# A change to a kernel

A Trainium2 kernel in Tile. Each change is traced through the code before it is run; then its result is given, and at the end why.

## The inputs

From the reference program:

~~~python
D_MODEL = 2048
BATCH = 1
SEQ = 1024
DEPTH = 1
ATTN_HEAD_DIM = 64
ATTN_WIDTH = D_MODEL // 2
ATTN_HEADS = ATTN_WIDTH // ATTN_HEAD_DIM
ATTN_KV_HEADS = ATTN_HEADS // 4
ATTN_GROUP = ATTN_HEADS // ATTN_KV_HEADS
ATTN_KV_COLS = ATTN_KV_HEADS * ATTN_HEAD_DIM
WINDOW = 128
BLOCK = 128
HALO = -(-WINDOW // BLOCK)
N_BUCKETS = 32
MAX_DISTANCE = 128
RET_WIDTH = D_MODEL - ATTN_WIDTH
RET_HEADS = 8
RET_VAL_DIM = RET_WIDTH // RET_HEADS
RET_KEY_DIM = RET_VAL_DIM // 2
RET_QK_COLS = RET_HEADS * RET_KEY_DIM
CHUNK = 128
ROPE_BASE = 10000.0
MIX_WIDTH = ATTN_WIDTH + RET_WIDTH
SPLIT_SIZES = (ATTN_WIDTH, ATTN_KV_COLS, ATTN_KV_COLS, ATTN_WIDTH,
               RET_QK_COLS, RET_QK_COLS, RET_WIDTH, RET_WIDTH)
IN_WIDTH = sum(SPLIT_SIZES)
EPS = 1e-6
kernel_name = 'hymba_swa_retention_block'
_drawn_inputs = setup_inputs
def setup_inputs(seed: int = 0) -> dict:
    key = jax.random.key(seed)
    ks = jax.random.split(key, 12)
    f32 = jnp.float32
    x = jax.random.normal(ks[0], (BATCH, SEQ, D_MODEL), f32)
    norm_w = 1.0 + 0.02 * jax.random.normal(ks[1], (DEPTH, D_MODEL), f32)
    w_in = jax.random.normal(ks[2], (DEPTH, D_MODEL, IN_WIDTH), f32) * D_MODEL ** -0.5
    attn_sink = 0.5 * jax.random.normal(ks[3], (DEPTH, ATTN_HEADS), f32)
    rel_bias = 0.1 * jax.random.normal(ks[4], (N_BUCKETS, ATTN_HEADS), f32)
    attn_out_norm_w = 1.0 + 0.02 * jax.random.normal(ks[5], (DEPTH, ATTN_WIDTH), f32)
    scales = jnp.log(2.0 ** (5.0 + jnp.arange(RET_HEADS, dtype=f32)) - 1.0)
    ret_decay_fwd = scales[None] + 0.05 * jax.random.normal(ks[6], (DEPTH, RET_HEADS), f32)
    ret_decay_bwd = scales[None] + 0.05 * jax.random.normal(ks[7], (DEPTH, RET_HEADS), f32)
    ret_gn_w = 1.0 + 0.02 * jax.random.normal(ks[8], (DEPTH, RET_WIDTH), f32)
    w_out = jax.random.normal(ks[9], (DEPTH, MIX_WIDTH, D_MODEL), f32) * MIX_WIDTH ** -0.5
    final_norm_w = 1.0 + 0.02 * jax.random.normal(ks[10], (D_MODEL,), f32)
    return {'x': x, 'norm_w': norm_w, 'w_in': w_in, 'attn_sink': attn_sink,
            'rel_bias': rel_bias, 'attn_out_norm_w': attn_out_norm_w,
            'ret_decay_fwd': ret_decay_fwd, 'ret_decay_bwd': ret_decay_bwd,
            'ret_gn_w': ret_gn_w, 'w_out': w_out, 'final_norm_w': final_norm_w}
def setup_inputs(seed=0):
    import zlib
    import numpy as np
    out = dict(_drawn_inputs(seed))
    spreads = {}
    factors = {'attn_sink': 8.0, 'attn_out_norm_w': 7.398, 'ret_gn_w': 8.0, 'final_norm_w': 2.863}
    for name, (base, spread) in spreads.items():
        noise = np.random.default_rng([zlib.crc32(name.encode()), seed]).standard_normal(out[name].shape)
        drawn = base * np.exp(spread * noise) if base else spread * noise
        out[name] = __import__('jax').numpy.asarray(drawn.astype(out[name].dtype))
    for name, factor in factors.items():
        out[name] = (out[name] * factor).astype(out[name].dtype)
    return out
~~~

## The kernel

This version passes the check below. Parts that the changes do not touch are left out, as marked.

~~~python
from collections import deque
from contextlib import ExitStack
import concourse.bass as bass
import concourse.tile as tile
from concourse import mybir
from concourse._compat import with_exitstack
from concourse.masks import make_identity
F32 = mybir.dt.float32
F32R = mybir.dt.float32r
AF = mybir.ActivationFunctionType
ALU = mybir.AluOpType
PSUM = bass.MemoryType.PSUM
DRAM = bass.MemoryType.DRAM
S, D, E = 1024, 2048, 5632
NK = D // 128
NT = S // 128
EPS = 1e-6
ATT, RET = 0, 1024
NT2 = 6
# ... lines 20 to 29 stand in the diff
    V, A, G, T, SP = nc.vector, nc.scalar, nc.gpsimd, nc.tensor, nc.sync
    dram = ctx.enter_context(tc.tile_pool(name="dram", bufs=1, space=DRAM))
    gd = dram.tile([2048, S], F32, name="gd")
    md = dram.tile([2048, S], F32, name="md")
    mpd = dram.tile([8, 128, 2, S], F32, name="mpd")
    kd = dram.tile([256, S], F32, name="kd")
    vd = dram.tile([4, 128, 8, 64], F32, name="vd")
    br = dram.tile([16, 512], F32, name="br")
    bd = dram.tile([16, 128, 512], F32, name="bd")
    dd = dram.tile([8, 128, 128], F32, name="dd")
# ... lines 40 to 47 stand in the diff
    hp = ctx.enter_context(tc.tile_pool(name="h", bufs=1))
    wp = ctx.enter_context(tc.tile_pool(name="w", bufs=1))
    com = ctx.enter_context(tc.tile_pool(name="com", bufs=1))
# ... lines 51 to 57 stand in the diff
    nsink = cp.tile([128, 16], F32, name="nsink")
    sink = cp.tile([128, 16], F32, name="sink")
    kdec = cp.tile([128, 16], F32, name="kdec")
    cdec = cp.tile([128, 16], F32, name="cdec")
# ... lines 62 to 65 left out
    phase = [stp]
    def nm(p):
        cnt[0] += 1
        return f"{p}{cnt[0]}"
    pend, given, serial = deque(), {}, {}
    def out_of(pool, shape, dt, tag, bufs):
        n = given[tag] = given.get(tag, -1) + 1
        last = max((k for k, x in enumerate(pend) if x[2][0] == tag and x[2][1] <= n - bufs), default=-1)
        for _ in range(last + 1):
            pend.popleft()[1]()
        t = pool.tile(shape, dt, tag=tag, name=nm(tag + "_"), bufs=bufs)
        serial[t.name] = (tag, n)
        return t
    def store(dst, src, t, then=None, delay=7):
        def go():
            SP.dma_start(dst, src)
            if then is not None:
                then()
        pend.append((pt[0] + delay, go, serial[t.name]))
    def flush(everything=False):
        while pend and (everything or pend[0][0] <= pt[0]):
            pend.popleft()[1]()
    def t2(dt=F32):
        return out_of(com, [128, 512], dt, "t2", NT2)
    def et_(tag):
# ... lines 91 to 102 stand in the diff
        return ps.tile([128, 512], F32, tag=tag, name=nm("ps" + tag), bufs=bufs)
    def pS():
        return psum("ST", 3)
    def pT():
        return psum("ST", 3)
    def pO():
        return psum("O", 1)
    def pM():
        return [psum("Ma", 2), psum("Ma", 2), psum("Mb", 2), psum("Mb", 2)]
    def tt(eng, o, x, y, op):
        eng.tensor_tensor(o, x, y, op)
    def stt(eng, o, x, s, y, op0, op1):
        eng.scalar_tensor_tensor(o, x, s, y, op0, op1)
    def split(o_hi, o_lo, x, eng=None):
        A.copy(o_hi, x)
        tt(eng or V, o_lo, x, o_hi.bitcast(F32), ALU.subtract)
    def rsqrt_small(v, k, tag, bufs=1):
        y = small(k, tag + "y", bufs)
        t = small(k, tag + "t", bufs)
        tt(G, y, v, mhalf[:, :k], ALU.pow)
        newton(t, v, y)
        return y, t
# ... lines 125 to 128 left out
    def col_to_rows(col, dst):
        for h in range(2):
            p = pS()
            for i in range(4):
                c = 4 * h + i
                T.matmul(
                    p[:, 128 * i : 128 * i + 128],
                    col[:, c : c + 1].to_broadcast([128, 128]),
                    ident,
                    start=(i == 0),
                    stop=True,
                    skip_group_check=True,
# ... lines 141 to 162 stand in the diff
    def pump(queue, n):
        while queue and n > 0:
            g, wait = queue[0]
            if wait is not None:
                if callable(wait):
                    if not wait():
                        return
                elif step[0] < wait:
                    return
            try:
                r = next(g)
            except StopIteration:
                queue.popleft()
# ... lines 176 to 182 stand in the diff
        if pt[0] >= due[0]:
            due[0] = max(due[0], pt[0] - 1) + pace[0]
            pump(jobs, 1)
        pump(post, 1)
        if pt[0] >= adue[0]:
            adue[0] = max(adue[0], pt[0] - 1) + apace[0]
            pump(aux, 1)
    def drain(queue, until):
        while until not in done:
            if not queue:
                flush(True)
                if until is None or until in done:
                    return
            g, _ = queue[0]
            try:
                queue[0] = (g, next(g))
            except StopIteration:
                queue.popleft()
    xraw, xrest = {}, {}
    def t4():
        return out_of(stp, [128, 1024], F32, "t4", 5)
    def x_load(k):
        if k < NK:
            xraw[k] = t4()
            if k:
                SP.dma_start(xraw[k], a["xT"][k])
            else:
                for z in range(2):
# ... lines 211 to 217 stand in the diff
        if k < NK:
            r = xraw.pop(k)
            n = nw[:, k : k + 1]
            if k >= 14:
                for z in range(2):
                    for part in range(2):
                        xrest[k, part, z] = rt(F32R)
            for z in (0, 512) if k == 0 or k >= 14 else (0,):
                z1 = z + 512 if k == 0 or k >= 14 else 1024
                hi, lo, x = hx(k, 0, z, z1), hx(k, 1, z, z1), r[:, z:z1]
# ... lines 228 to 232 left out
    rb = []
# ... lines 234 to 237 left out
        SP.dma_start(sink, bass.AP(tensor=sb.tensor, offset=sb.offset, ap=[[0, 128], [1, 16]]))
# ... lines 239 to 266 left out
        tiles = {}
# ... lines 268 to 280 left out
        s2 = ssq.rearrange("p (t h) -> p t h", h=2)
# ... lines 282 to 285 left out
        for _ in range(7):
# ... lines 287 to 290 left out
        apace[0] = 2.7
        yield
    def decay():
# ... lines 294 to 306 left out
        u, z, z2, acc, lg = (small(24, n) for n in ("lu", "lz", "lz2", "lacc", "lg"))
# ... lines 308 to 342 left out
        for p in range(4):
            t = t2()
            o = t[:, 0:256]
            A.activation(o[:, 0:128], ab[:, 256:384], AF.Exp, scale=lg[:, 16 + p : 17 + p])
            A.activation(o[:, 128:256], ab[:, 384:512], AF.Exp, scale=lg[:, 20 + p : 21 + p])
# ... lines 348 to 390 stand in the diff
        for b, t in enumerate(tiles):
            et, hf = b // 2, b % 2
            stt(V, t, t, 0.125, rb[hf], ALU.mult, ALU.mult)
            store(kd[128 * et : 128 * et + 128, 512 * hf : 512 * hf + 512], t, t)
            yield
    def q_post(i, tiles):
        for b, t in enumerate(tiles):
            et, hf = b // 2, b % 2
            for part in range(2):
                x = t2(F32R)
                if part == 0:
                    A.copy(x, t)
                    hi = x
                else:
                    tt(V, x, t, hi.bitcast(F32), ALU.subtract)
                last = (lambda: done.add(("qa", i))) if b == 3 and part else None
                store(qsd[2 * i + et, part, :, 512 * hf : 512 * hf + 512], x.bitcast(F32), x, last)
            yield
    def rope_post(i, tiles):
        for b, t in enumerate(tiles):
            et, hf = b // 2, b % 2
# ... lines 412 to 429 stand in the diff
        att = phase[0]
        def k4(dt):
            return att.tile([128, 1024], dt, tag="k4", name=nm("k4_"), bufs=3)
        kh, kl, vs = k4(F32R), k4(F32R), k4(F32R)
        bias, qj, P, PT, st = {}, {}, {}, {}, {}
        def load_bias(h):
            bias[h] = att.tile([128, 384], F32, tag="bias", name=nm("bias"), bufs=3)
# ... lines 437 to 453 left out
        for hf in range(2):
# ... lines 455 to 532 left out
    def attn_sum(g):
        for kk in (2 * g, 2 * g + 1):
            for hf in range(2):
                sl = slice(512 * hf, 512 * hf + 512)
                x, y = t2(), t2()
                for part, z in ((0, x), (1, y)):
# ... lines 539 to 544 stand in the diff
                if kk:
                    A.activation(y, x, AF.Square)
                    tt(G, acc[0][:, sl], acc[0][:, sl], y, ALU.add)
                else:
# ... lines 549 to 554 stand in the diff
            T.matmul(
                p[:, 2 * t : 2 * t + 2], acc[0][:, 128 * t : 128 * t + 128], ones,
                start=(t == 0), stop=True, skip_group_check=True,
            )
        V.tensor_scalar(v, p[:, 0:16].rearrange("p (t z) -> p t z", z=2)[:, :, 0], 1.0 / 1024, EPS, ALU.mult, ALU.add)
        y, t = rsqrt_small(v, 8, "an")
        tt(V, y, y, t, ALU.mult)
        for _ in range(5):
# ... lines 563 to 568 left out
    def ret_job(p):
# ... lines 570 to 711 left out
            (),
            ((o_tr, 1, 1),),
        ):
# ... lines 715 to 754 stand in the diff
        if count[kind, i] == 4:
            done.add((kind, i))
    def evac(u, b, p, st):
        kind, i = STD[u]
        hf = b % 2
        d = t2()
        if kind in ("va", "vr"):
# ... lines 762 to 773 left out
            if kind == "vr":
                dst = vrd[i, :, 2 * b : 2 * b + 2, :]
                store(dst, d.rearrange("p (c e) -> p c e", c=2), d, lambda: one_more("vr", i))
        elif kind == "ka":
            (V.tensor_copy if b % 2 else A.copy)(d, p)
        else:
# ... lines 780 to 790 stand in the diff
    x_load(1)
    w_load(1)
    x_load(2)
    x_load(3)
    G.memset(ones, 1.0)
    A.copy(ones[:, 0:1], ones[:, 1:2])
    w_split(0)
    x_split(0)
    x_split(1)
# ... lines 800 to 809 stand in the diff
    def attention(g):
        yield ready(("qa", g), ("bias", g), "att")
        yield from attn_job(g)
# ... lines 813 to 818 stand in the diff
    for u, (kind, i) in enumerate(STD):
        if u == 2:
            drain(aux, "rows")
        banks = [pS(), pS(), pT(), pO()] if u in (2, 4) else pM()
        st = []
        last_u = u == NS - 1
        for pos in range(NK):
# ... lines 826 to 834 left out
            if u == U_ATT and pos == 0:
                drain(aux, "decay")
                flush(True)
                ph_ctx.close()
                phase[0] = ph_ctx.enter_context(tc.tile_pool(name="att", bufs=1, reuse_waits="tile"))
                acc[0] = phase[0].tile([128, 1024], F32, tag="acc", name="acc")
                done.add("att")
                for g in range(1, 4):
                    aux.append((bias_copies(g), None))
# ... lines 844 to 849 stand in the diff
                        c_split(r)
                for r in range(2 * pos - 4, 2 * pos - 2):
                    c_load(0, r)
            wh, wl = wsp[wi]
            first, last = pos == 0, pos == NK - 1
            for b in range(4):
                p = banks[b]
# ... lines 857 to 872 left out
                if last:
                    if u >= 1:
                        drain(aux, "rb")
                    evac(u, b, p, st)
                point()
            if kk == 1:
                del wsp[wi]
        if kind == "ka":
            post.append((k_post(st), None))
        elif kind == "qa":
# ... lines 883 to 1176 stand in the diff
    first = np.array([12, 16, 23, 32, 46, 64, 91])
    large = 8 + np.searchsorted(first, n, side="right")
    bucket = np.where(n < 8, n, large) + np.where(np.arange(512) > 255, 16, 0)
# ... lines 1180 to 1203 left out
def _layout(i):
# ... lines 1205 to 1208 left out
    qa, ka, va, ga, qr, kr, vr, gr = 0, 1024, 1280, 1536, 2560, 3072, 3584, 4608
    def columns(kind, n):
        if kind == "qk":
            return np.concatenate([w[:, qr + 128 * n : qr + 128 * n + 128], w[:, kr + 128 * n : kr + 128 * n + 128]], axis=1)
        c0 = {"qa": qa, "ka": ka, "va": va, "ga": ga, "vr": vr, "gr": gr}[kind] + 256 * n
        c = w[:, c0 : c0 + 256]
        return c[:, paired(256)] if kind == "ga" else c
# ... lines 1216 to 1234 stand in the diff
        "attn_sink": np.asarray(i["attn_sink"]),
        "rel_bias": np.asarray(i["rel_bias"]),
        "ret_decay_fwd": np.asarray(i["ret_decay_fwd"]),
        "ret_decay_bwd": np.asarray(i["ret_decay_bwd"]),
        "final_norm_w": np.asarray(i["final_norm_w"]),
# ... lines 1240 to 1257 left out
~~~

## The check

Each version is built for the chip and then run in the instruction-level simulator with its race detector on. The run must end, and the outputs must be finite and agree with the reference within bounds. A version can fail by a data race, a semaphore race, a deadlock, NaN or inf, wrong values, a read of memory that it has not written, or a refusal by the build. The simulator fills memory that was never written with NaN and refuses most reads of bytes that still belong to an earlier tile. Tile gives a tile its slot at its first write; tiles of one tag take their slots in the order in which the code first writes them, while other ready work may be reordered; a deadlock over slots is found when the kernel is built. The race detector takes semaphore waits and drains, with what follows from them, as order. Queue order serves between TensorE's matmuls and transposes, except in the row-tile case below; on another engine it does not order a compute instruction's write after an earlier compute instruction's read, whatever the distance. It also counts as data races, when nothing orders them, two engines on one PSUM bank and 32-partition quadrant, reads included; two matmuls from different row tiles of one tiling mode into one bank and quadrant; and two Pool instructions in which different Q7 cores both read or both write the same 16 partitions, the cores being counted from each operand's start partition. A wait on an engine's compute instruction covers its earlier compute instructions. Most reads of SBUF or PSUM bytes last written under another tensor's name are refused, padding included.

## Change 1, to the kernel above

~~~diff
--- before.py
+++ after.py
@@ -20,10 +20,17 @@
 STD = [("ka", 0), ("va", 0), ("qa", 0), ("qa", 1), ("qa", 2), ("qa", 3)]
 for _p in range(4):
     STD += [("qk", _p), ("vr", _p)]
-FAST = [("ga", _p) for _p in range(4)] + [("gr", _p) for _p in range(4)]
-U_ATT = 5
-NS, NF = len(STD), len(FAST)
+STD += [("ga", _p) for _p in range(4)] + [("gr", _p) for _p in range(4)]
+U_ATT, U_RET = 5, 15
+NS = len(STD)
 W_STD = 8 * NS
+W_OUT = [
+    (f, u, p, j)
+    for f in range(2)
+    for u in range(2)
+    for p in ((0, 1, 2, 3, 6, 4, 5) if f and u else (0, 1, 2, 3, 4, 6, 5))
+    for j in range(4)
+]
 @with_exitstack
 def hybrid_block(ctx: ExitStack, tc: tile.TileContext, a: dict, out: bass.AP):
     nc = tc.nc
@@ -40,8 +47,9 @@
     qdd = dram.tile([4, 128, 2, 128], F32, name="qdd")
     rbd = dram.tile([128, S], F32, name="rbd")
     qsd = dram.tile([8, 2, 128, S], F32, name="qsd")
-    cd = dram.tile([2, 28, 128, 512], F32, name="cd")
-    yd = dram.tile([NF, 4, 128, 512], F32, name="yd")
+    cd = dram.tile([2, 4, 4, 128, 512], F32, name="cd")
+    wd = dram.tile([2, 2, 4, 4, 128, 512], F32, name="wd")
+    yd = dram.tile([2, 16, 128, 512], F32, name="yd")
     rqk = dram.tile([4, 2, 128, S], F32, name="rqk")
     vrd = dram.tile([4, 128, 8, 256], F32, name="vrd")
     cp = ctx.enter_context(tc.tile_pool(name="const", bufs=1))
@@ -51,7 +59,9 @@
     ps = ctx.enter_context(tc.tile_pool(name="ps", bufs=1, space=PSUM))
     ph_ctx = ctx.enter_context(ExitStack())
     stp = ph_ctx.enter_context(tc.tile_pool(name="start", bufs=1))
-    hT = hp.tile([128, 28, 1024], F32R, name="hT")
+    def h4(n, dt=F32R):
+        return hp.tile([128, 4, 1024], dt, tag=f"h{n}", name=f"h{n}{'r' if dt == F32R else 'f'}", bufs=1)
+    H = [h4(n) for n in range(7)]
     ident = cp.tile([128, 128], F32, name="ident")
     nw = cp.tile([128, NK], F32, name="nw")
     ew = cp.tile([128, 16], F32, name="ew")
@@ -91,12 +101,12 @@
         return out_of(com, [128, 512], F32, tag, 2 if tag == "e12" else 1)
     def rt(dt):
         return wp.tile([128, 512], dt, tag="r", name=nm("r"), bufs=8)
+    wide = [None]
     def wpair(i):
-        return w_high(), w_low()
-    def w_high():
-        return wp.tile([128, 512], F32R, tag="wh", name=nm("wh"), bufs=3)
-    def w_low():
-        return wp.tile([128, 512], F32R, tag="wl", name=nm("wl"), bufs=4)
+        pool = wp if wide[0] is None or i % 2 else wide[0]
+        return tuple(pool.tile([128, 512], F32R, tag=t, name=nm(t), bufs=2) for t in ("wh", "wl"))
+    def wc_():
+        return out_of(com, [128, 512], F32, "wc", 3)
     def small(k, tag, bufs=1):
         return phase[0].tile([128, k], F32, tag=tag, name=nm(tag), bufs=bufs)
     def psum(tag, bufs):
@@ -141,22 +151,51 @@
                 )
             A.copy(dst[h], p)
     wraw, wsp = {}, {}
-    n_w = [W_STD]
+    n_w = W_STD + len(W_OUT)
     def w_src(i):
-        if i >= W_STD:
-            return a["w_out"][(i - W_STD) % 64]
-        u, j = divmod(i, 8)
-        return a["w_in"][8 * u + (j + 7) % 8 if u == NS - 1 else i]
+        if i < W_STD:
+            u, j = divmod(i, 8)
+            return a["w_in"][8 * u + (j + 7) % 8 if u == NS - 1 else i]
+        f, u, p, j = W_OUT[i - W_STD]
+        return wd[f, u, p - 2, j] if 2 <= p <= 5 else quarter(f, u, j, {0: 0, 1: 2, 6: 3}[p])
+    def quarter(f, u, j, q):
+        return a["w_out"][16 * (2 * u + q % 2) + 8 * f + j + 4 * (q // 2)]
     def w_load(i):
-        if i < n_w[0] and i not in wraw and i not in wsp:
+        if i < n_w and i not in wraw and i not in wsp:
             r = et_(("e11", "e21")[i % 2] if i < W_STD else ("e11", "e22", "e21", "e12")[i % 4])
             SP.dma_start(r, w_src(i))
             wraw[i] = r
     def w_split(i):
-        if i < n_w[0] and i not in wsp:
+        if i < n_w and i not in wsp:
             hi, lo = wpair(i)
-            split(hi, lo, wraw.pop(i), G if i < W_STD else V)
+            split(hi, lo, wraw.pop(i), V if i >= W_STD and W_OUT[i - W_STD][0] else G)
             wsp[i] = (hi, lo)
+    def w_combine(f, us, tile):
+        for u in us:
+            for j in range(4):
+                x, y = tile(), tile()
+                SP.dma_start(x, quarter(f, u, j, 1))
+                SP.dma_start(y, quarter(f, u, j, 0))
+                yield
+                yield
+                tt(V, y, x, y, ALU.subtract)
+                store(wd[f, u, 1, j], y, y)
+                z = tile()
+                SP.dma_start(z, quarter(f, u, j, 3))
+                yield
+                yield
+                tt(V, x, z, x, ALU.subtract)
+                store(wd[f, u, 2, j], x, x)
+                tt(V, z, z, y, ALU.subtract)
+                store(wd[f, u, 0, j], z, z)
+                yield
+                v = tile()
+                SP.dma_start(v, quarter(f, u, j, 2))
+                yield
+                yield
+                tt(V, v, v, z, ALU.subtract)
+                store(wd[f, u, 3, j], v, v)
+                yield
     jobs, aux, post = deque(), deque(), deque()
     step = [0]
     done = set()
@@ -176,7 +215,7 @@
                 continue
             queue[0] = (g, r)
             n -= 1
-    pt, due, pace, adue, apace = [0], [0], [3.1], [0], [2.0]
+    pt, due, pace, adue, apace = [0], [0], [3.4], [0], [2.0]
     def point():
         pt[0] += 1
         flush()
@@ -211,7 +250,7 @@
                     SP.dma_start(xraw[k][:, 512 * z : 512 * z + 512], a["xT"][k][:, 512 * z : 512 * z + 512])
     def hx(k, part, c0, c1):
         if k < 14:
-            return hT[:, 2 * k + part, c0:c1]
+            return H[k // 2][:, 2 * (k % 2) + part, c0:c1]
         z = c0 // 512
         return xrest[k, part, z][:, c0 - 512 * z : c1 - 512 * z]
     def x_split(k):
@@ -348,43 +387,6 @@
             store(qdd[p], o.rearrange("p (d i) -> p d i", d=2), t, (lambda: done.add("decay")) if p == 3 else None)
             if p % 2:
                 yield
-    def combine(ph):
-        loaded = {}
-        def load(j):
-            loaded[j] = [t4() for _ in range(2)]
-            for y in range(2):
-                SP.dma_start(loaded[j][y], a["xT"][8 * ph + 4 * y + j])
-        load(0)
-        yield
-        load(1)
-        yield
-        for j in range(4):
-            b = []
-            for y in range(2):
-                k = 8 * ph + 4 * y + j
-                for z in range(2):
-                    b.append(loaded[j][y][:, 512 * z : 512 * z + 512])
-                    stt(V, b[-1], b[-1], nw[:, k : k + 1], rb[z], ALU.mult, ALU.mult)
-                yield
-            b11, b12, b21, b22 = b
-            for p, x, y in ((0, b11, 0), (6, b22, 1), (1, b21, 1)):
-                store(cd[ph, 4 * p + j], x, loaded[j][y])
-            def less(p, x, y):
-                c = out_of(stp, [128, 512], F32, "crow", 8)
-                tt(V, c, x, y, ALU.subtract)
-                last = (lambda: done.add(("built", ph))) if (j, p) == (3, 5) else None
-                store(cd[ph, 4 * p + j], c, c, last)
-                return c
-            c1 = less(3, b12, b11)
-            yield
-            c2 = less(2, b22, c1)
-            yield
-            less(4, b22, b12)
-            yield
-            less(5, b21, c2)
-            if j + 2 < 4:
-                load(j + 2)
-            yield
     def k_post(tiles):
         while "rb" not in done:
             yield
@@ -412,18 +414,27 @@
             sl = slice(512 * hf, 512 * hf + 512)
             cs = et_("e22")
             SP.dma_start(cs, a["cos"][:, sl])
-            for _ in range(4):
+            for _ in range(3):
                 yield
             sh = t2()
             V.stream_shuffle(sh, t, [z ^ 1 for z in range(32)])
             tt(G, t, t, cs, ALU.mult)
+            for _ in range(4):
+                yield
             sn = et_("e22")
             SP.dma_start(sn, a["sin"][:, sl])
-            for _ in range(5):
+            for _ in range(6):
                 yield
             tt(V, sh, sh, sn, ALU.mult)
             tt(V, t, t, sh, ALU.add)
             store(rqk[i, et, :, sl], t, t, lambda: one_more("qk", i))
+            yield
+    def g_post(kind, i, tiles):
+        for b, t in enumerate(tiles):
+            et, hf = b // 2, b % 2
+            A.activation(t, t, AF.Silu)
+            c = (0 if kind == "ga" else 8) + 2 * i + et
+            store(gd[128 * c : 128 * c + 128, 512 * hf : 512 * hf + 512], t, t, lambda: one_more(kind, i))
             yield
     acc = [None]
     def attn_job(g):
@@ -539,6 +550,7 @@
                     SP.dma_start(z, mpd[kk, 64 * part : 64 * part + 64, :, sl].rearrange("d h t -> (d h) t"))
                 yield
                 yield
+                yield
                 tt(V, x, x, y, ALU.add)
                 last = (lambda: done.add(("sum", g))) if kk % 2 and hf else None
                 store(md[128 * kk : 128 * kk + 128, sl], x, x, last)
@@ -549,6 +561,8 @@
                     A.activation(acc[0][:, sl], x, AF.Square)
                 yield
     def attn_norm():
+        for _ in range(5):
+            yield
         v = small(8, "anv")
         p = pS()
         for t in range(8):
@@ -715,40 +729,49 @@
             for f, *args in todo:
                 f(*args)
             yield
-    omix = {}
-    def orow(r, part):
-        return hT[:, r, 512 * part : 512 * part + 512] if r < 28 else omix[r][part]
-    mixing = deque()
     def premix(kk):
         for hf in range(2):
             sl = slice(512 * hf, 512 * hf + 512)
-            r, g, n = t2(), t2(), t2()
+            r, g = t2(), t2()
             SP.dma_start(r, md[128 * kk : 128 * kk + 128, sl])
             SP.dma_start(g, gd[128 * kk : 128 * kk + 128, sl])
-            SP.dma_start(n, rbd[:, sl])
-            yield
-            yield
-            tt(G, g, g, n, ALU.mult)
+            if kk < 8:
+                n = t2()
+                SP.dma_start(n, rbd[:, sl])
+                yield
+                yield
+                tt(G, g, g, n, ALU.mult)
             yield
             yield
             stt(V, r, r, ew[:, kk : kk + 1], g, ALU.mult, ALU.mult)
-            store(md[128 * kk : 128 * kk + 128, sl], r, r, (lambda: done.add(("pre", kk))) if hf else None)
-    def mixed_load(kk, hf):
-        r, g = t2(), None
-        sl = slice(512 * hf, 512 * hf + 512)
-        SP.dma_start(r, md[128 * kk : 128 * kk + 128, sl])
-        if kk >= 8:
-            g = t2()
-            SP.dma_start(g, gd[128 * kk : 128 * kk + 128, sl])
-        mixing.append((kk, hf, r, g))
-    def mixed_row():
-        kk, hf, r, g = mixing.popleft()
-        if g is not None:
-            stt(V, r, r, ew[:, kk : kk + 1], g, ALU.mult, ALU.mult)
-        row = 16 * hf + kk
-        if row >= 28:
-            omix[row] = (rt(F32R), rt(F32R))
-        split(orow(row, 0), orow(row, 1), r)
+            store(md[128 * kk : 128 * kk + 128, sl], r, r, (lambda: done.add(("pre", kk))) if hf else None, 2)
+    def q_mix(f, j, q):
+        kk = 8 * f + j + 4 * (q % 2)
+        return md[128 * kk : 128 * kk + 128, 512 * (q // 2) : 512 * (q // 2) + 512]
+    def combine(f, j):
+        yield ready(("pre", 8 * f + j), ("pre", 8 * f + 4 + j))
+        q = [t2() for _ in range(4)]
+        for n in (0, 2, 3, 1):
+            SP.dma_start(q[n], q_mix(f, j, n))
+        yield
+        yield
+        yield
+        c = t2()
+        tt(V, c, q[0], q[2], ALU.subtract)
+        store(cd[f, 2, j], c, c, None, 2)
+        tt(V, q[2], q[2], q[3], ALU.add)
+        store(cd[f, 1, j], q[2], q[2], None, 2)
+        yield
+        tt(V, q[0], q[2], q[0], ALU.subtract)
+        store(cd[f, 0, j], q[0], q[0], None, 2)
+        tt(V, q[1], q[1], q[0], ALU.subtract)
+        store(cd[f, 3, j], q[1], q[1], lambda: done.add(("comb", f, j)), 2)
+        yield
+    def row_src(f, r):
+        p, j = divmod(r, 4)
+        if p in (2, 3, 4, 6):
+            return cd[f, {2: 0, 3: 1, 4: 2, 6: 3}[p], j]
+        return q_mix(f, j, {0: 0, 1: 1, 5: 3}[p])
     count = {}
     def one_more(kind, i):
         count[kind, i] = count.get((kind, i), 0) + 1
@@ -780,11 +803,11 @@
             tt(V, d, p, rb[hf], ALU.mult)
         st.append(d)
     staged = {}
-    def c_load(ph, r):
+    def c_load(f, r):
         staged[r] = t2()
-        SP.dma_start(staged[r], cd[ph, r])
+        SP.dma_start(staged[r], row_src(f, r))
     def c_split(r):
-        split(hT[:, r, 0:512], hT[:, r, 512:1024], staged.pop(r))
+        split(H[r // 4][:, r % 4, 0:512], H[r // 4][:, r % 4, 512:1024], staged.pop(r))
     SP.dma_start(nw, a["nw"])
     w_load(0)
     x_load(0)
@@ -800,10 +823,9 @@
     aux.append((setup(), 2))
     aux.append((sumsq(), 9))
     aux.append((bias_rows(), None))
-    aux.append((combine(0), None))
     aux.append((bias_copies(0), None))
-    aux.append((combine(1), None))
     aux.append((decay(), None))
+    aux.append((w_combine(0, (0, 1), wc_), None))
     att_open = [False]
     def ready(*names):
         return lambda: all(n in done for n in names)
@@ -813,6 +835,9 @@
     def after(gen, *names):
         yield ready(*names)
         yield from gen
+    def retention(p):
+        yield ready(("qk", p), ("vr", p), "ret")
+        yield from ret_job(p)
     for g in range(4):
         jobs.append((attention(g), None))
     jobs.append((after(attn_norm(), ("sum", 3)), None))
@@ -844,6 +869,23 @@
                 for g in range(4):
                     aux.append((after(attn_sum(g), ("attn", g)), None))
                 apace[0] = 3.0
+            if u == U_RET and pos == 0:
+                drain(jobs, ("attn", 3))
+                drain(aux, ("sum", 3))
+                drain(jobs, "attn_norm")
+                flush(True)
+                ph_ctx.close()
+                phase[0] = ph_ctx.enter_context(tc.tile_pool(name="ret", bufs=1, reuse_waits="tile"))
+                done.add("ret")
+                pace[0], apace[0] = 3.8, 2.4
+                for g in range(4):
+                    jobs.append((retention(g), None))
+                for c in range(8):
+                    aux.append((after(premix(c), ("ga", c // 2)), None))
+                for j in range(4):
+                    aux.append((combine(0, j), None))
+            if last_u and pos == 2:
+                drain(aux, ("comb", 0, 3))
             if last_u and pos >= 2:
                 for r in range(2 * pos - 6, 2 * pos - 4):
                     if r >= 0:
@@ -883,294 +925,183 @@
             post.append((q_post(i, st), None))
         elif kind == "qk":
             post.append((rope_post(i, st), None))
-    raws, sums, ready_w, banks, outs = {}, {}, {}, {}, {}
-    def raw_load(q, names):
-        if q < 2 * NF:
-            for x in names:
-                raws[q, x] = rt(F32)
-                SP.dma_start(raws[q, x], a["w_fast"][q, x])
-    loads = {}
-    for q in range(2 * NF):
-        loads[q, 2], loads[q, 4] = [(q + 1, (0, 1))], [(q + 1, (2, 3))]
-    def prep_sums(q, p):
-        eng = V if q >= NF else G
-        if p == 2:
-            s1, s2 = rt(F32), rt(F32)
-            sums[q] = (s1, s2)
-            tt(eng, s1, raws[q, 2], raws[q, 3], ALU.add)
-            tt(eng, s2, s1, raws[q, 0], ALU.subtract)
-        elif p == 4:
-            w2 = raws[q, 2]
-            tt(eng, w2, raws[q, 0], w2, ALU.subtract)
-    def prep(q, p):
-        src = {0: raws[q, 0], 1: raws[q, 1], 4: raws.get((q, 2)), 5: raws.get((q, 3))}.get(p)
-        if src is None:
-            src = sums[q][0 if p == 3 else 1]
-        hi, lo = wpair(q)
-        split(hi, lo, src, G)
-        ready_w[q, p] = (hi, lo)
-        if p == 2:
-            tt(V if q >= NF else G, src, raws[q, 1], src, ALU.subtract)
-        for at, names in loads.get((q, p), ()):
-            raw_load(at, names)
-    def multiply(q, p):
-        if p in (0, 1, 3):
-            banks[q, "abc"[(0, 1, 3).index(p)]] = psum("Ma" if p == 0 else "Mb", 2)
-        bank = banks[q, {0: "a", 2: "a", 4: "a", 5: "a", 1: "b", 3: "c", 6: "c"}[p]]
-        wh, wl = ready_w.pop((q, p))
-        for j in range(4):
-            ws = slice(128 * j, 128 * j + 128)
-            hh, hl = hT[:, 4 * p + j, 0:512], hT[:, 4 * p + j, 512:1024]
-            T.matmul(bank, wh[:, ws], hh, start=(j == 0 and p in (0, 1, 3)), stop=False, skip_group_check=True)
-            T.matmul(bank, wh[:, ws], hl, start=False, stop=False, skip_group_check=True)
-            T.matmul(bank, wl[:, ws], hh, start=False, stop=(j == 3), skip_group_check=True)
-            point()
-    def partial(q, b):
-        if (q, b) not in outs:
-            outs[q, b] = et_(("e11", "e12", "e21", "e22")[b])
-            if q >= NF:
-                SP.dma_start(outs[q, b], yd[q - NF, b])
-        return outs[q, b]
-    def collect(q, p):
-        x, ph = q % NF, q // NF
-        ba, bb, bc = (banks.get((q, c)) for c in "abc")
-        def take(b, bank):
-            o = partial(q, b)
-            if ph:
-                tt(V, o, bank, o, ALU.add)
-            else:
-                A.copy(o, bank)
-            return o
-        if p == 0:
-            take(0, ba)
-        elif p == 1:
-            tt(V, outs[q, 0], bb, outs[q, 0], ALU.add)
-            deliver(q, 0)
-        elif p == 2:
-            take(1, ba)
-        elif p == 4:
-            o = take(3, ba)
-            tt(V, o, bc, o, ALU.add)
-            deliver(q, 3)
-        elif p == 5:
-            take(2, ba)
-            deliver(q, 2)
-        elif p == 6:
-            tt(V, outs[q, 1], bc, outs[q, 1], ALU.add)
-            deliver(q, 1)
-    def deliver(q, b):
-        t = outs.pop((q, b))
-        if q < NF:
-            store(yd[q, b], t, t)
-            return
-        kind, i = FAST[q - NF]
-        et, hf = b // 2, b % 2
-        sl = slice(512 * hf, 512 * hf + 512)
-        def finished():
-            one_more(kind, i)
-        A.activation(t, t, AF.Silu)
-        c = (0 if kind == "ga" else 8) + 2 * i + et
-        store(gd[128 * c : 128 * c + 128, sl], t, t, finished)
-    slots = []
-    for q in range(2 * NF + 2):
-        for qq, p in ((q, 0), (q - 1, 4), (q, 1), (q - 1, 6), (q, 2), (q - 1, 5), (q, 3)):
-            if 0 <= qq < 2 * NF:
-                slots.append((qq, p))
-    LAST = 2 * NF - 1
-    def retention(p):
-        yield ready(("qk", p), ("vr", p), "ret")
-        yield from ret_job(p)
-    raw_load(0, (0, 1, 2, 3))
-    prep(*slots[0])
+        elif kind in ("ga", "gr"):
+            post.append((g_post(kind, i, st), None))
     for r in range(26, 28):
         c_split(r)
-    prep_sums(*slots[2])
-    prep(*slots[1])
+    drain(jobs, ("ret", 3))
+    drain(post, None)
+    flush(True)
+    ph_ctx.close()
+    outp = phase[0] = wide[0] = ph_ctx.enter_context(tc.tile_pool(name="outp", bufs=1, reuse_waits="tile"))
+    fw = outp.tile([128, D], F32, name="fw")
+    s_ = a["final_norm_w"]
+    SP.dma_start(fw, bass.AP(tensor=s_.tensor, offset=s_.offset, ap=[[0, 128], [1, D]]))
+    E = {}
+    squares, yrows = {}, {}
+    def y_block(u, e, t):
+        tok, c0 = 512 * (e // 2) + 128 * t, 1024 * u + 512 * (e % 2)
+        return slice(tok, tok + 128), slice(c0, c0 + 512)
+    def e_load(f, u, e):
+        if f and u and e >= 2:
+            yrows[e] = h4(e - 2, F32)
+        for t in range(4):
+            if f and u and e < 2:
+                d = rt(F32)
+            elif f and u:
+                d = yrows[e][:, t, 0:512]
+            elif f and e == 2 and t:
+                d = wc_()
+            else:
+                d = out_of(outp, [128, 512], F32, "acc", 13)
+            rows, cols = y_block(u, e, t)
+            SP.dma_start(d, yd[u, 4 * e + t] if f else a["x"][rows, cols])
+            E[f, u, e, t] = d
+    def e_done(f, u, e, t):
+        d = E[f, u, e, t]
+        if not f:
+            store(yd[u, 4 * e + t], d, d)
+            return
+        tt8 = 4 * (e // 2) + t
+        if tt8 not in squares:
+            squares[tt8] = small(4, "yq", 8)
+        c = 2 * u + e % 2
+        x = t2()
+        A.activation(x, d, AF.Square, accum_out=squares[tt8][:, c : c + 1])
+        if not u or e == 3:
+            _, cols = y_block(u, e, t)
+            weigh.append((d, cols))
+    weigh = deque()
+    def finish(e2, t):
+        v = small(1, "fv", 2)
+        V.tensor_reduce(v, squares[4 * e2 + t], mybir.AxisListType.X, ALU.add)
+        V.tensor_scalar(v, v, 1.0 / D, EPS, ALU.mult, ALU.add)
+        y, w = rsqrt_small(v, 1, "f", 2)
+        tt(V, y, y, w, ALU.mult)
+        for u, e in ((0, 2 * e2), (0, 2 * e2 + 1), (1, 2 * e2), (1, 2 * e2 + 1)):
+            d = E[1, u, e, t]
+            rows, cols = y_block(u, e, t)
+            if not u or e == 3:
+                A.activation(d, d, AF.Copy, scale=y)
+            else:
+                stt(V, d, d, y, fw[:, cols], ALU.mult, ALU.mult)
+            SP.dma_start(out[rows, cols], d)
+    def finish_last(p):
+        e, t = 2, 3
+        d = E[1, 1, e, t]
+        rows, cols = y_block(1, e, t)
+        v0, v = small(1, "fv0"), small(1, "fv", 2)
+        q4 = squares[7]
+        tt(V, v0, q4[:, 0:1], q4[:, 1:2], ALU.add)
+        tt(V, v0, v0, q4[:, 3:4], ALU.add)
+        V.tensor_scalar(v0, v0, 1.0 / D, EPS, ALU.mult, ALU.add)
+        h = small(2, "fh")
+        x = t2()
+        for z in range(2):
+            c = slice(256 * z, 256 * z + 256)
+            tt(V, d[:, c], p[:, c], d[:, c], ALU.add)
+            A.activation(x[:, c], d[:, c], AF.Square, accum_out=h[:, z : z + 1])
+        stt(V, v, h[:, 0:1], 1.0 / D, v0, ALU.mult, ALU.add)
+        stt(V, v, h[:, 1:2], 1.0 / D, v, ALU.mult, ALU.add)
+        y, w = rsqrt_small(v, 1, "f", 2)
+        tt(V, d, d, fw[:, cols], ALU.mult)
+        tt(V, y, y, w, ALU.mult)
+        for n, (u, e) in enumerate(((0, 2), (1, 3), (0, 3), (1, 2))):
+            d = E[1, u, e, 3]
+            rows, cols = y_block(u, e, 3)
+            if n % 2 == 0:
+                A.activation(d, d, AF.Copy, scale=y)
+            else:
+                V.tensor_scalar(d, d, y, None, ALU.mult)
+            SP.dma_start(out[rows, cols], d)
+    for j in range(4):
+        for kk in (8 + j, 12 + j):
+            aux.append((premix(kk), None))
+        if j:
+            aux.append((combine(1, j - 1), None))
+    aux.append((combine(1, 3), None))
+    apace[0] = 1.3
     step[0] = 16 * NS
-    old, coming, mix_next = deque(), deque(), [0]
-    for n, (q, p) in enumerate(slots):
-        if n + 2 < len(slots):
-            prep(*slots[n + 2])
-        if n + 3 < len(slots):
-            prep_sums(*slots[n + 3])
-        if n + 1 < len(slots):
-            q1, p1 = slots[n + 1]
-            if q1 >= NF and p1 in (0, 2, 4, 5):
-                partial(q1, {0: 0, 2: 1, 4: 3, 5: 2}[p1])
-        multiply(q, p)
-        collect(q, p)
-        for _ in range(2):
-            if old and old[0][0] <= n:
-                c_split(old.popleft()[1])
-            if coming:
-                r = coming.popleft()
+    coming = deque()
+    xset = None
+    into = {0: (0,), 1: (0,), 2: (1,), 3: (3,), 4: (3,), 5: (2,), 6: (1,)}
+    e_load(0, 0, 0)
+    nprod = len(W_OUT) // 4
+    for n in range(nprod):
+        f, u, p, _ = W_OUT[4 * n]
+        final = f == 1 and u == 1
+        if p == 0:
+            sets = ([psum("Ma", 2), psum("Ma", 2), psum("Mb", 2), psum("Mb", 2)], [pS(), pS(), pT(), pO()])
+            X, Y = sets if (2 * f + u) % 2 == 0 else sets[::-1]
+        banks = Y if p in (1, 3, 6) else X
+        if p == 0:
+            e_load(f, u, 1)
+        elif p == 2:
+            e_load(f, u, 3)
+        elif p == 3:
+            e_load(f, u, 2)
+        elif p == 6 and (f, u) != (1, 1):
+            e_load(*((f, 1) if not u else (1, 0)), 0)
+        if (f, u, p) == (0, 1, 0):
+            drain(aux, ("comb", 1, 3))
+            flush(True)
+        def done_with(t):
+            e = into[p][0]
+            if final and p == 5 and t == 3:
+                finish_last(banks[t])
+                return
+            d = E[f, u, e, t]
+            tt(V, d, banks[t], d, ALU.add)
+            if p in (1, 5) or (p == 4) or (p == 6):
+                e_done(f, u, e, t)
+            if final and p == 5:
+                finish(1, t)
+        def products(j, t):
+            wh, wl = wsp[W_STD + 4 * n + j]
+            hh, hl = (H[p][:, j, 512 * z + 128 * t : 512 * z + 128 * t + 128] for z in range(2))
+            fresh = j == 0 and p in (0, 1, 3)
+            T.matmul(banks[t], hh, wh, start=fresh, stop=False, skip_group_check=True)
+            T.matmul(banks[t], hh, wl, start=False, stop=False, skip_group_check=True)
+            T.matmul(banks[t], hl, wh, start=False, stop=(j == 3), skip_group_check=True)
+        def stream(i):
+            w_split(i + 1)
+            w_load(i + 2)
+            w_load(i + 3)
+        if final and p == 5:
+            for j in range(4):
+                stream(W_STD + 4 * n + j)
+            for t in range(4):
+                for j in range(4):
+                    products(j, t)
+                    point()
+                done_with(t)
+        else:
+            for j in range(4):
+                stream(W_STD + 4 * n + j)
+                for t in range(4):
+                    products(j, t)
+                    if j == 3:
+                        done_with(t)
+                    point()
+                if coming and (f, u) == (0, 1):
+                    c_split(coming.popleft())
+                if weigh:
+                    d, cols = weigh.popleft()
+                    tt(V, d, d, fw[:, cols], ALU.mult)
+        for j in range(4):
+            wsp.pop(W_STD + 4 * n + j)
+        if (f, u) == (0, 1):
+            while coming:
+                c_split(coming.popleft())
+            for r in range(4 * p, 4 * p + 4):
                 c_load(1, r)
-                old.append((n + 1, r))
-        if q == NF - 1:
-            coming.extend(4 * p + j for j in range(4))
-        if (q, p) == (1, 2):
-            drain(jobs, ("attn", 3))
-            drain(aux, ("sum", 3))
-            drain(jobs, "attn_norm")
-            flush(True)
-            ph_ctx.close()
-            phase[0] = ph_ctx.enter_context(tc.tile_pool(name="ret", bufs=1, reuse_waits="tile"))
-            done.add("ret")
-            pace[0], apace[0] = 3.3, 2.0
-            for g in range(4):
-                jobs.append((retention(g), None))
-            for kk in range(8):
-                aux.append((after(premix(kk), ("ga", kk // 2)), None))
-        if n >= slots.index((LAST, 0)):
-            stage = n - slots.index((LAST, 0))
-            if stage == 0:
-                drain(aux, ("pre", 7))
-            for _ in range(2):
-                kk = mix_next[0]
-                if kk >= 14 or (kk >= 12 and ("gr", 2) not in done):
-                    break
-                mix_next[0] += 1
-                if kk >= 8:
-                    drain(jobs, ("ret", (kk - 8) // 2))
-                mixed_load(kk, 0)
-                if len(mixing) > 1:
-                    mixed_row()
-        if (q, p) == (LAST, 6):
-            n_w[0] = W_STD + 112
-            w_load(W_STD)
-            w_load(W_STD + 1)
-            w_split(W_STD)
-    assert mix_next[0] == 14, mix_next
-    while mixing:
-        mixed_row()
-    base = 16 * NS
-    outp = None
-    half1 = deque(range(16))
-    for hf in range(2):
-        ys = []
-        for cb in range(4):
-            un = 4 * hf + cb
-            if un == 7:
-                break
-            banks4 = pM() if un % 2 == 0 else [pS(), pS(), pT(), pO()]
-            for k in range(NK):
-                s = 16 * un + k
-                step[0] = base + s
-                wi = W_STD + s
-                w_split(wi + 1)
-                w_load(wi + 2)
-                w_load(wi + 3)
-                if un == 0 and k == 9:
-                    drain(jobs, ("ret", 3))
-                    mixed_load(14, 0)
-                    mixed_load(15, 0)
-                if un == 0 and k == 11:
-                    mixed_row()
-                    mixed_row()
-                if un == 0 and k == 14:
-                    ph_ctx.close()
-                    outp = phase[0] = ph_ctx.enter_context(tc.tile_pool(name="outp", bufs=1, reuse_waits="tile"))
-                    fw = outp.tile([128, D], F32, name="fw")
-                    s_ = a["final_norm_w"]
-                    SP.dma_start(fw, bass.AP(tensor=s_.tensor, offset=s_.offset, ap=[[0, 128], [1, D]]))
-                wh, wl = wsp.pop(wi)
-                mhs, mls = orow(16 * hf + k, 0), orow(16 * hf + k, 1)
-                for b in range(4):
-                    p = banks4[b]
-                    mh, ml = mhs[:, 128 * b : 128 * b + 128], mls[:, 128 * b : 128 * b + 128]
-                    T.matmul(p, mh, wh, start=(k == 0), stop=False)
-                    T.matmul(p, mh, wl, start=False, stop=False)
-                    T.matmul(p, ml, wh, start=False, stop=(k == NK - 1))
-                    if k == NK - 1:
-                        evac_out(nc, a, outp, ys, hf, cb, b, p, nm, t2)
-                    point()
-                if un and hf == 0 and (half1 or mixing) and k % 2:
-                    if half1:
-                        mixed_load(half1.popleft(), 1)
-                    if len(mixing) > 1 or not half1:
-                        mixed_row()
-                if un >= 4 and un <= 6:
-                    i0 = 16 * (un - 4) + k
-                    if i0 % 3 == 0 and i0 // 3 < 16:
-                        kk = i0 // 3
-                        r = t2()
-                        SP.dma_start(r, a["w_out"][48 + kk])
-                        split(hT[:, kk, 0:512], hT[:, kk, 512:1024], r, G)
-        if hf == 0:
-            aux.append((finish_out(nc, ys, [0, 1, 2, 3], fw, out, hf, rsqrt_small, small), None))
-        else:
-            for b in range(4):
-                p = psum("Ma" if b < 2 else "Mb", 2)
-                for k in range(NK):
-                    mh = orow(16 + k, 0)[:, 128 * b : 128 * b + 128]
-                    ml = orow(16 + k, 1)[:, 128 * b : 128 * b + 128]
-                    wh, wl = hT[:, k, 0:512], hT[:, k, 512:1024]
-                    T.matmul(p, mh, wh, start=(k == 0), stop=False)
-                    T.matmul(p, mh, wl, start=False, stop=False)
-                    T.matmul(p, ml, wh, start=False, stop=(k == NK - 1))
-                if b < 3:
-                    evac_out(nc, a, outp, ys, hf, 3, b, p, nm, t2)
-                    for _ in finish_out(nc, ys, [b], fw, out, hf, rsqrt_small, small):
-                        pass
-                else:
-                    finish_last(nc, a, outp, ys[b], p, fw, out, rsqrt_small, small, nm, t2)
-def evac_out(nc, a, outp, ys, hf, cb, b, p, nm, t2):
-    if cb == 0:
-        y = outp.tile([128, D], F32, tag="y", name=nm("y"), bufs=4)
-        q = outp.tile([128, 4], F32, tag="yq", name=nm("yq"), bufs=8)
-        ys.append((y, q))
-    y, q = ys[b]
-    r = t2()
-    tok = 512 * hf + 128 * b
-    sl = slice(512 * cb, 512 * cb + 512)
-    nc.sync.dma_start(r, a["x"][tok : tok + 128, sl])
-    nc.vector.tensor_tensor(y[:, sl], p, r, ALU.add)
-    nc.scalar.activation(r, y[:, sl], AF.Square, accum_out=q[:, cb : cb + 1])
-def finish_out(nc, ys, which, fw, out, hf, rsqrt_small, small):
-    V = nc.vector
-    for b in which:
-        y, q = ys[b]
-        v = small(1, "fv")
-        V.tensor_reduce(v, q, mybir.AxisListType.X, ALU.add)
-        V.tensor_scalar(v, v, 1.0 / D, EPS, ALU.mult, ALU.add)
-        r, t = rsqrt_small(v, 1, "f")
-        V.tensor_tensor(r, r, t, ALU.mult)
-        tok = 512 * hf + 128 * b
-        for cb in range(4):
-            sl = slice(512 * cb, 512 * cb + 512)
-            V.scalar_tensor_tensor(y[:, sl], y[:, sl], r, fw[:, sl], ALU.mult, ALU.mult)
-            nc.sync.dma_start(out[tok : tok + 128, sl], y[:, sl])
-            yield
-def finish_last(nc, a, outp, yq, p, fw, out, rsqrt_small, small, nm, t2):
-    V, A = nc.vector, nc.scalar
-    y, q = yq
-    tok = S - 128
-    r = t2()
-    nc.sync.dma_start(r, a["x"][tok : tok + 128, 1536:2048])
-    v0, v = small(1, "fv0"), small(1, "fv")
-    V.tensor_reduce(v0, q[:, 0:3], mybir.AxisListType.X, ALU.add)
-    V.tensor_scalar(v0, v0, 1.0 / D, EPS, ALU.mult, ALU.add)
-    for cb in range(3):
-        sl = slice(512 * cb, 512 * cb + 512)
-        V.tensor_tensor(y[:, sl], y[:, sl], fw[:, sl], ALU.mult)
-    h = small(2, "fh")
-    for z in range(2):
-        sl, c = slice(1536 + 256 * z, 1792 + 256 * z), slice(256 * z, 256 * z + 256)
-        V.tensor_tensor(y[:, sl], p[:, c], r[:, c], ALU.add)
-        nc.scalar.activation(r[:, c], y[:, sl], AF.Square, accum_out=h[:, z : z + 1])
-    sl = slice(1536, 2048)
-    V.scalar_tensor_tensor(v, h[:, 0:1], 1.0 / D, v0, ALU.mult, ALU.add)
-    V.scalar_tensor_tensor(v, h[:, 1:2], 1.0 / D, v, ALU.mult, ALU.add)
-    s, t = rsqrt_small(v, 1, "f")
-    V.tensor_tensor(s, s, t, ALU.mult)
-    V.tensor_tensor(y[:, sl], y[:, sl], fw[:, sl], ALU.mult)
-    for cb in (0, 2, 1, 3):
-        sl = slice(512 * cb, 512 * cb + 512)
-        if cb < 2:
-            A.activation(y[:, sl], y[:, sl], AF.Copy, scale=s)
-        else:
-            V.tensor_scalar(y[:, sl], y[:, sl], s, None, ALU.mult)
-        nc.sync.dma_start(out[tok : tok + 128, sl], y[:, sl])
+                coming.append(r)
+        if (f, u, p) == (1, 0, 0):
+            while coming:
+                c_split(coming.popleft())
+        if final and p == 6:
+            for t in range(4):
+                finish(0, t)
 def _constants():
     import numpy as np
     n = np.abs(np.arange(512) - 255)
@@ -1216,19 +1147,12 @@
     def paired(n):
         return np.arange(n).reshape(-1, 2, 64).transpose(0, 2, 1).reshape(-1)
     units = [columns(*u).reshape(8, 2, 128, 256).transpose(0, 2, 1, 3).reshape(8, 128, 512) for u in STD]
-    fast = [
-        columns(*u).reshape(2, 2, 4, 128, 2, 128)[h].transpose(3, 0, 2, 1, 4).reshape(2, 2, 128, 512)
-        for h in range(2)
-        for u in FAST
-    ]
-    fast = [f.reshape(4, 128, 512) for f in fast]
     ew = np.concatenate([np.asarray(i["attn_out_norm_w"])[0][paired(1024)], np.asarray(i["ret_gn_w"])[0]])
     wo = np.concatenate([wo[:1024][paired(1024)], wo[1024:]])
     d = {
         "x": x,
         "xT": np.ascontiguousarray(x.T).reshape(NK, 128, S),
         "w_in": np.concatenate(units, axis=0),
-        "w_fast": np.stack(fast),
         "w_out": np.ascontiguousarray(wo.reshape(16, 128, 4, 512).transpose(2, 0, 1, 3)).reshape(64, 128, 512),
         "nw": np.ascontiguousarray(np.asarray(i["norm_w"])[0].reshape(NK, 128).T),
         "ew": np.ascontiguousarray(ew.reshape(16, 128).T),
~~~

### Trace

1. Hunks in order.
- `STD` gains the eight `ga`/`gr` units (`NS` 22). `W_OUT` lists 28 products of four weight tiles, over f, u, p, j.
- DRAM: `cd` becomes [2,4,4,...], `wd` [2,2,4,4,128,512] is new, `yd` becomes [2,16,...].
- `hT` becomes seven tags `h0..h6`; `wh`/`wl` go to 2 buffers each, partly in the last phase pool; tag `wc` with 3 is new.
- `quarter`, `w_combine` are new; `w_src` and `combine` are rewritten, and `row_src`, `g_post` are new.
- `premix` gains kk 8..15; `c_load`/`c_split` read by `row_src`.
- `aux` gets `w_combine(0, (0, 1), wc_)`; the `ret` phase now opens at unit 15.
- The fast half-product phase and the old output phase go; a loop over 28 products with `E`, `e_done`, `finish`, `finish_last` replaces them.
- `w_fast` leaves the host layout.

2. Is the algebra of the activations right? `q_mix(f, j, q)` takes row block 8f+j+4(q%2) and token half q//2, so q0..q3 are A11, A12, A21, A22. `combine` makes A11−A21 in slot 2, S1=A21+A22 in slot 1, S2=S1−A11 in slot 0 and S4=A12−S2 in slot 3. `row_src` sends p=2 to S2, 3 to S1, 4 to A11−A21, 6 to S4, 0 to A11, 1 to A12, 5 to A22. These are the Winograd left operands.

3. And of the weights? `quarter(f, u, j, q)` indexes `16*(2*u + q % 2) + 8*f + j + 4*(q//2)`, and `w_out` is laid out as 16·column block + row block, so q0..q3 are B11, B12, B21, B22. In `w_combine`, y becomes B12−B11 (`wd` slot 1, p=3), x becomes B22−B12 (slot 2, p=4), z becomes B22−y (slot 0, p=2) and v becomes B21−z (slot 3, p=5), the negative of the usual T4, so it is added. p=6 takes B22 directly. The pairing agrees.

4. Do the accumulations follow? X opens at p=0 (`fresh`) and is read by p=0 (nothing yet beyond P1): `into[0]` is e=0. Y opens afresh at p=1 with A12·B21, also e=0, so C11=P1+P2. X then takes p=2 (P1+P6); e=1 receives it. Y opens again at p=3 with P5, added to e=3. X after p=4 is U3, added to e=3, giving U3+P5=C22. Y after p=6 is P5+S4·B22, added to e=1, giving C12. X after p=5 is C21, added to e=2. The final order 6, 4, 5 keeps every sum, since p=6 touches Y alone. Correct.

5. Do the three buffers of `wc` suffice inside `w_combine`? For the first j, x, y, z have serials 0, 1, 2. v is serial 3 and needs one freed slot; `out_of` issues queued stores up to serial 0 first, and x's last reader is its own store. For the next j, x is serial 4 and needs another freed slot, such as that of y, whose last use is `tt(V, z, z, y, ...)`, already traced. No live tile is needed at that point.

6. Can the 13 `acc` slots lock up? At p=6 of (0,1), e=0 (serials 16..19) is finished, while 20..31 are live: twelve, leaving one slot. `e_load(1, 0, 0)` asks for serials 32..35; 33 awaits the release of one of 20..31, whose stores are written later in the code. The p=6 products and those stores do not depend on the load of 33, so other ready work goes on and frees one. For (1,0) the twelve tiles of e=0, 1, 3 and one of e=2 make exactly 13, with three in `wc`. No cycle appears.

7. `yrows[e] = h4(e - 2, F32)` reuses tags h1 at p=2 and h0 at p=3 of (1,1). Their last matmuls are p=1 and p=0 of the same pass, traced earlier. Tile orders the slot release, so that reuse closes.

8. PSUM: X and Y alternate between the four `Ma`/`Mb` banks and the three `ST` plus one `O`. Each bank carries its own accumulation, and the vector reads of X at p=2 precede the p=4 matmuls in the trace, so Tile serialises that bank. The Trainium skill's PSUM page says a synchronised read of a partial sum inside a group is allowed. `start` falls on j=0 of p=0, 1, 3 only, which clears the whole bank just when a new sum begins.

9. Who writes `wd` before it is read? The reads are in `w_src`: `return wd[f, u, p - 2, j] if 2 <= p <= 5 else ...`. The writers are the four `store(wd[f, u, ...], ...)` in `w_combine`. For f=0 the call is `aux.append((w_combine(0, (0, 1), wc_), None))`; it covers u=0 and 1, all j, all four slots. It stands before the `combine(0, j)` jobs in `aux`, so `drain(aux, ("comb", 0, 3))` in the last unit runs it out first, and the stores leave `pend` in FIFO order. The f=0 reads follow their writes.

10. For f=1, where is the call? After f=0's 14 products `W_OUT` continues with f=1, u=0: n=14 is p=0, n=16 is p=2. The latter's tiles come from `wd[1, 0, 0, j]`. The queues receive, in the printed changes: `w_combine(0, ...)`, `retention`, `premix(c)` for 0..7, `combine(0, j)`, then `premix(8+j)`, `premix(12+j)` and `combine(1, j)`. None calls `w_combine` with f=1. The parts left out are unchanged, and the name is new with this change, so they cannot call it either. The `tile` argument of `w_combine` is only ever `wc_`.

11. Could something else fill that half? `wd` is created by `dram.tile([2, 2, 4, 4, 128, 512], ...)`, and the only stores naming it use `f` of the running `w_combine`. So `wd[1]`, 32 tiles, is never written. `stream(i)` calls `w_load(i + 2)` and `w_load(i + 3)`; near the end of n=15 this issues `SP.dma_start(r, wd[1, 0, 0, 0])`, then `w_split` copies the tile to `wh` and the products use it. Nothing skips the load: `n_w = W_STD + len(W_OUT)` includes it. The fault holds on every schedule.

12. Remaining: `combine` holds five `t2` tiles of six and its q-tiles are queued for store before further allocation; `drain(aux, ("comb", 1, 3))` plus `flush(True)` comes before row loads for f=1. The sizes of the phase pools are partly left out, so the space total cannot be formed; `wp` gives back 6 KiB and `com` takes 6.

13. Weighing: the algebra, slots and banks hold as far as printed. The certain fault is that the second half of `wd` is loaded without ever having been written. It should be met as a read of unwritten memory; its NaN would otherwise spread through the f=1 products into the outputs, so E is the nearest alternative, and a build-time slot or space refusal is a lesser one.

Verdict before the run: it reads memory that it has not written, or goes out of bounds (chance of passing: 3 in 100).

### Result

The version produced NaN or inf.

~~~text
NonfiniteError: wd_69 has 65536 nan elements, 100%
~~~

## Trying a fix

Steps 10 and 11 found it: `wd_69` with 65536 NaN elements, one 128 by 512 tile, is `wd`'s f=1 half, whose `w_combine` call is missing. Separately, the last p=4 product queues four tiles on `weigh` but pops one; three must be weighed before `finish(1, t)`.

~~~diff
--- before.py
+++ after.py
@@ -885,4 +885,5 @@
                 for j in range(4):
                     aux.append((combine(0, j), None))
+                aux.append((w_combine(1, (0, 1), wc_), None))
             if last_u and pos == 2:
                 drain(aux, ("comb", 0, 3))
@@ -1069,4 +1070,7 @@
             w_load(i + 3)
         if final and p == 5:
+            while weigh:
+                d, cols = weigh.popleft()
+                tt(V, d, d, fw[:, cols], ALU.mult)
             for j in range(4):
                 stream(W_STD + 4 * n + j)
~~~

The new job precedes `combine(1, 3)` in `aux`, so `drain(aux, ("comb", 1, 3))` and `flush(True)` at n=7 complete every `wd[1]` store before n=16, and before `e_load(1, 0, 2)` takes the three `wc` slots. No buffer is added. The emptied `weigh` gives the last blocks their `fw` factor. The output loop now runs on real f=1 data for the first time, so a hidden race or wrong value remains the risk; passing is more likely. Chance of passing: 77 in 100.

The patched version passed the check.

The run confirms both hunks together; neither was tested alone, and the patched version was not run on a chip. They cure the fault and keep the change whole. The new job stands in `aux` ahead of `premix(8)` to `premix(15)`, which wait behind what is left of it. The cause's "three must be weighed before `finish(1, t)`" holds for t = 1 and 2; t = 3 goes to `finish_last(banks[t])`. Its "is `wd`'s f=1 half" is too wide: 65536 elements are one of the 32 tiles of that half.

## Why change 1 failed

The rule comes from the check: memory that was never written holds NaN, so each index that `W_OUT` reads from `wd` needs a writer. Before the change the weight sums were formed in SBUF from the input `w_fast`, and `combine` was queued for both halves.

The second rule comes from the code: `finish` and `finish_last` scale e = 3 tiles by `y` alone, so `fw` has to be applied first.

A chip would be harmed too: by the code, 8 of the 28 products (f = 1, p = 2 to 5) would use whatever bytes lay in DRAM, finite or not (not run).

The trace in hindsight. The cause was found, but its form was missed: step 13 expected it to be "met as a read of unwritten memory", whereas the message is a non-finite report, on `wd_69` itself rather than an output. Steps 10 and 11 decided it.

Step 5: y's "last use is `tt(V, z, z, y, ...)`" is false; its queued store, popped at the latest when v is allocated, follows. Step 11: "near the end of n=15" is false; entry 64 of `W_OUT` is requested at j = 1.

Step 13's weighing overlooks `weigh`, whose shortfall no run showed alone; the patched version empties it in the p = 5 branch. Step 10's list omits `g_post`, which writes only `gd`. Step 12's "its q-tiles are queued for store before further allocation" is false: `c = t2()` comes before any of their stores, and `q[3]` is never stored. Its space doubt is settled by the runs: the failing version was built and ran, and the patch adds no buffer.

To carry over. When a change stages derived operands in DRAM by a generator called per phase index, match every index that the consumer's list reads to a call that writes it, before checking slots and algebra. Count likewise what joins and leaves each queue up to its last reader.
